# A change to a kernel

A Trainium2 kernel in Tile for eight cores. Each change is traced through the code before it is run; then its result is given, and at the end why.

## The inputs

From the reference program:

~~~python
D_MODEL = 1024
BATCH = 1
SEQ = 1024
DEPTH = 1
CHUNK = 64
D_MIX = D_MODEL
D_POOL = D_MIX // 2
POOL_WINDOWS = (2, 4, 8, 16)
N_POOL_GROUPS = len(POOL_WINDOWS)
POOL_GROUP = D_POOL // N_POOL_GROUPS
D_SGU = D_MIX - D_POOL
SGU_HEADS = 4
SGU_HEAD_DIM = D_SGU // SGU_HEADS
SGU_BLOCK = 128
D_IN = D_POOL + 2 * D_SGU
PEER_HEADS = 8
N_KEYS = 128
N_EXPERTS = N_KEYS * N_KEYS
PEER_TOPK = 16
D_QUERY = 256
D_HALF = D_QUERY // 2
PEER_TOKEN_BLOCK = 128
EPS = 1e-6
kernel_name = "hybrid_pool_sgu_peer_block"
_drawn_inputs = setup_float32
def setup_float32(seed: int = 0) -> dict:
    key = jax.random.key(0)
    ks = jax.random.split(key, 16)
    f32 = jnp.float32
    L, D = DEPTH, D_MODEL
    x = jax.random.normal(ks[0], (BATCH, SEQ, D), f32)
    norm1_g = 1.0 + 0.02 * jax.random.normal(ks[1], (L, D), f32)
    w_in = jax.random.normal(ks[2], (L, D, D_IN), f32) * D ** -0.5
    pool_w = jax.random.normal(ks[3], (L, N_POOL_GROUPS, POOL_GROUP, POOL_GROUP), f32) * POOL_GROUP ** -0.5
    pool_scale = 1.0 + 0.02 * jax.random.normal(ks[4], (L, D_POOL), f32)
    sgu_norm_g = 1.0 + 0.02 * jax.random.normal(ks[5], (L, D_SGU), f32)
    sgu_w = jax.random.normal(ks[6], (L, SGU_HEADS, SGU_BLOCK, SGU_BLOCK), f32) * SGU_BLOCK ** -0.5
    sgu_b = 1.0 + 0.02 * jax.random.normal(ks[7], (L, SGU_HEADS, SGU_BLOCK), f32)
    w_out = jax.random.normal(ks[8], (L, D_MIX, D), f32) * D_MIX ** -0.5
    norm2_g = 1.0 + 0.02 * jax.random.normal(ks[9], (L, D), f32)
    peer_wq = jax.random.normal(ks[10], (L, D, PEER_HEADS * D_QUERY), f32) * D ** -0.5
    peer_keys = jax.random.normal(ks[11], (L, 2, PEER_HEADS, N_KEYS, D_HALF), f32) * D_HALF ** -0.5
    peer_u = jax.random.normal(ks[12], (L, N_EXPERTS, D), f32) * D ** -0.5
    peer_v = jax.random.normal(ks[13], (L, N_EXPERTS, D), f32) * PEER_HEADS ** -0.5
    final_g = 1.0 + 0.02 * jax.random.normal(ks[14], (D,), f32)
    return {"x": x, "norm1_g": norm1_g, "w_in": w_in, "pool_w": pool_w,
            "pool_scale": pool_scale, "sgu_norm_g": sgu_norm_g, "sgu_w": sgu_w,
            "sgu_b": sgu_b, "w_out": w_out, "norm2_g": norm2_g, "peer_wq": peer_wq,
            "peer_keys": peer_keys, "peer_u": peer_u, "peer_v": peer_v,
            "final_g": final_g}
def setup_float32(seed=0):
    import zlib
    import numpy as np
    out = dict(_drawn_inputs(seed))
    spreads = {}
    factors = {'pool_scale': 11.663,
     'sgu_norm_g': 17.765,
     'sgu_b': 16.108,
     'norm2_g': 9.971,
     'final_g': 8.182}
    for name, (base, spread) in spreads.items():
        noise = np.random.default_rng([zlib.crc32(name.encode()), seed]).standard_normal(out[name].shape)
        drawn = base * np.exp(spread * noise) if base else spread * noise
        out[name] = __import__('jax').numpy.asarray(drawn.astype(out[name].dtype))
    for name, factor in factors.items():
        out[name] = (out[name] * factor).astype(out[name].dtype)
    return out
def setup_inputs():
    return {k: jnp.asarray(v).astype(jnp.bfloat16) for k, v in setup_float32(0).items()}
~~~

## The kernel

This version passes the check below. Parts that the changes do not touch are left out, as marked.

~~~python
from contextlib import ExitStack
import numpy as np
import ml_dtypes
import concourse.bass as bass
import concourse.tile as tile
from concourse import mybir
P = 128
ALL = [list(range(8))]
AF = mybir.ActivationFunctionType
OP = mybir.AluOpType
AX = mybir.AxisListType
F32 = mybir.dt.float32
BF = mybir.dt.bfloat16
I32 = mybir.dt.int32
NEG = -3.0e38
WINDOWS = (2, 4, 8, 16)
def input_shard_spec():
    c = ("core_a", "core_b", "hbm")
    return {"peer_wq": (None, None, c), "peer_keys": (None, None, c, None, None)}
def _bands():
    main = np.zeros((8, P, 4, P), np.float32)
    halo = np.zeros((8, 16, 4, 16), np.float32)
# ... lines 23 to 35 left out
def kernel(tc: tile.TileContext, ins: dict, outs: list) -> None:
# ... lines 37 to 46 left out
    iota_i_d = nc.inline_tensor(np.tile(np.arange(P, dtype=np.int32), (P, 1)), name="iotai_c")
    TB, GT = 16, 32
    NS = 32
    ND = P - NS
    iota_e_d = nc.inline_tensor(
        np.tile(np.repeat(np.arange(P, dtype=np.float32), TB), (P, 1)).astype(b16), name="iotae_c")
# ... lines 53 to 58 left out
    with (
        tc.sbuf_pool(name="mem", bufs=1) as mem,
        tc.psum_pool(name="ps", bufs=2) as pp,
    ):
        sizes = {F32: 4, I32: 4, BF: 2}
        cursor = {"E1": 152 * 1024, "L1": 168 * 1024, "G": 190 * 1024}
        limit = {"E1": 190 * 1024, "L1": 184 * 1024, "G": 212832}
        def at(off, shape, dt, name):
            return mem.tile(shape, dt, name=name, offset=off)
        def in_(region, shape, dt, name):
            n = int(np.prod(shape[1:])) * sizes[dt]
            off = cursor[region]
            cursor[region] = off + (n + 31) // 32 * 32
            assert cursor[region] <= limit[region], (region, name)
            return mem.tile(shape, dt, name=name, offset=off)
        x_own = in_("E1", [P, 1024], BF, "x_own")
        x_halo = in_("E1", [16, 1024], BF, "x_halo")
        ident = in_("G", [P, P], BF, "ident")
        w_in_s = at(114688, [P, 3, 8, 512], BF, "w_in_s")
        w_in_v = w_in.rearrange("(k p) (c n) -> p c k n", p=P, n=512)
        def load_w_in(c, k, n):
            nc.sync.dma_start(out=w_in_s[:, c, k:k + n, :], in_=w_in_v[:, c, k:k + n, :])
        vecs = in_("G", [24, P], BF, "vecs")
        load_w_in(2, 0, 2)
        nc.scalar.dma_start(out=ident[:], in_=ident_d[:, :])
        nc.scalar.dma_start(out=vecs[0:8, :], in_=ins["norm1_g"][0].rearrange("(a b) -> a b", b=P))
        nc.scalar.dma_start(out=vecs[8:16, :], in_=ins["norm2_g"][0].rearrange("(a b) -> a b", b=P))
        nc.scalar.dma_start(out=vecs[16:20, :], in_=ins["pool_scale"][0].rearrange("(a b) -> a b", b=P))
        nc.scalar.dma_start(out=vecs[20:24, :], in_=ins["sgu_norm_g"][0].rearrange("(a b) -> a b", b=P))
        pid = nc.sync.partition_id()
        nc.sync.dma_start(out=x_own[:], in_=x[bass.ds(pid * P, P), :])
        nc.sync.dma_start(out=x_halo[:], in_=x[bass.ds((pid * P + 1008) % 1024, 16), :])
        for k in range(2, 8, 2):
            load_w_in(2, k, 2)
        sgu_w = in_("E1", [P, 4, P], BF, "sgu_w")
        nc.sync.dma_start(out=sgu_w[:], in_=ins["sgu_w"][0].rearrange("h (a r) j -> (h a) r j", r=4))
        for k in range(0, 8, 2):
            load_w_in(0, k, 2)
        band = in_("E1", [P, 512], BF, "band")
        bhalo = in_("E1", [P, 64], BF, "bhalo")
        nc.gpsimd.memset(bhalo[:], 0.0)
        nc.sync.dma_start(out=band[:], in_=band_d[bass.ds(pid, 1), :, :].rearrange("a p f -> (a p) f"))
        nc.sync.dma_start(out=bhalo[0:16, :], in_=bhalo_d[bass.ds(pid, 1), :, :].rearrange("a p f -> (a p) f"))
        pool_w = in_("E1", [P, 4, P], BF, "pool_w")
        nc.sync.dma_start(out=pool_w[:], in_=ins["pool_w"][0].rearrange("g c d -> c g d"))
        for k in range(0, 8, 2):
            load_w_in(1, k, 2)
        sgu_b = in_("E1", [P, 512], BF, "sgu_b")
        nc.sync.dma_start(
            out=sgu_b[:], in_=ins["sgu_b"][0].rearrange("h i -> (h i)").unsqueeze(0).to_broadcast([P, 512]))
        w_out_s = at(139264, [P, 8, 1024], BF, "w_out_s")
        w_out_v = w_out.rearrange("(k p) n -> p k n", p=P)
        for n in range(2):
            for k in range(0, 8, 4):
                nc.sync.dma_start(out=w_out_s[:, k:k + 4, n * 512:(n + 1) * 512],
                                  in_=w_out_v[:, k:k + 4, n * 512:(n + 1) * 512])
        keys = at(106 * 1024, [P, 2, P], BF, "keys")
        nc.sync.dma_start(out=keys[:], in_=ins["peer_keys"][0, :, 0].rearrange("p k d -> k p d"))
        wq_s = at(96 * 1024, [P, 8, 256], BF, "wq_s")
        nc.sync.dma_start(out=wq_s[:], in_=wq.rearrange("(k p) n -> p k n", p=P))
        xs = in_("E1", [P, 1024], BF, "xs")
        u_v = u_tab.rearrange("(c i p) d -> c p i d", c=8, p=P)[bass.ds(pid, 1)].rearrange("c p i d -> (c p) i d")
        u_h = [at(16384 * n, [P, 8, 1024], BF, f"u_s{n}") for n in range(2)]
        EARLY = 6
        for i in range(0, EARLY, 2):
            nc.sync.dma_start(out=u_h[0][:, i:i + 2, :], in_=u_v[:, i:i + 2, :])
        nc.sync.dma_start(out=xs[ND:P, :], in_=ins["norm2_g"][0].unsqueeze(0).to_broadcast([NS, 1024]))
        iota_i = in_("G", [P, P], I32, "iota_i")
        mhalf = in_("G", [P, 1], F32, "mhalf")
        nc.gpsimd.memset(mhalf[:], -0.5)
        def rstd_of(ms, rows, nm, lo=0, eps=1e-6):
            r = in_("G", [P, 1], F32, nm + "_r")
            nc.gpsimd.tensor_scalar(r[lo:lo + rows, :], ms, eps, None, OP.add)
            nc.gpsimd.tensor_tensor(r[lo:lo + rows, :], r[lo:lo + rows, :], mhalf[lo:lo + rows, :], OP.pow)
            return r[lo:lo + rows, :]
        def keep_warm(n):
            for _ in range(n):
                pw = pp.tile([P, 512], F32, name="pw", tag="g")
                nc.tensor.matmul(pw[:], warm[:, 0:P], warm[:], start=True, stop=True)
        warm = in_("E1", [P, 512], BF, "warm")
        nc.vector.memset(warm[:], 0.0)
        wg = in_("E1", [P, 1], F32, "wg")
        nc.scalar.activation(wg[:], warm[:, 0:1], AF.Gelu_apprx_tanh)
        keep_warm(11)
        pt = pp.tile([P, 1024], BF, name="pt", tag="tr")
        nc.tensor.transpose(pt[:, 0:24], vecs[:], ident[0:24, 0:24])
        vcol = in_("G", [P, 24], F32, "vcol")
        nc.vector.tensor_copy(vcol[:], pt[:, 0:24])
        g1, g2, psc, gsg = vcol[:, 0:8], vcol[:, 8:16], vcol[:, 16:20], vcol[:, 20:24]
# ... lines 148 to 151 left out
        r1 = rstd_of(ss1[:, 0:1], P, "n1")
        r1h = in_("E1", [P, 1], F32, "r1h")
        nc.vector.memset(r1h[:], 0.0)
        nc.gpsimd.tensor_copy(r1h[0:16, :], rstd_of(ss1[0:16, 1:2], 16, "n1h"))
        xgT = in_("E1", [P, 8, 144], BF, "xgT")
        pt = pp.tile([P, 1024], BF, name="pt", tag="tr")
        for k in range(8):
            nc.tensor.transpose(pt[:, k * P:(k + 1) * P], x_own[:, k * P:(k + 1) * P], ident[:])
        for k in (0, 4):
            nc.vector.tensor_tensor(
                xgT[:, k:k + 4, 16:144], pt[:, k * P:(k + 4) * P].rearrange("p (k t) -> p k t", t=P),
                g1[:, k:k + 4].unsqueeze(2).to_broadcast([P, 4, P]), OP.mult)
        pt = pp.tile([P, 1024], BF, name="pt", tag="tr")
        for k in range(8):
            nc.tensor.transpose(pt[:, k * 16:(k + 1) * 16], x_halo[:, k * P:(k + 1) * P], ident[0:16, 0:16])
        nc.vector.tensor_tensor(
            xgT[:, :, 0:16], pt[:, 0:128].rearrange("p (k t) -> p k t", t=16),
            g1.unsqueeze(2).to_broadcast([P, 8, 16]), OP.mult)
        keep_warm(4)
        pa = pp.tile([P, 512], F32, name="pa", tag="a")
        pv = pp.tile([P, 512], F32, name="pv", tag="b")
        ph = pp.tile([P, 512], F32, name="ph", tag="b")
        pu = pp.tile([P, 512], F32, name="pu", tag="a")
        for c, pzs in ((2, (pv,)), (0, (pa, ph)), (1, (pu,))):
            for k in range(8):
                for pz in pzs:
                    lhs = xgT[:, k, 0:P] if pz is ph else xgT[:, k, 16:144]
                    nc.tensor.matmul(pz[:], lhs, w_in_s[:, c, k, :], start=k == 0, stop=k == 7)
        wsT = in_("E1", [P, 4, P], BF, "wsT")
        pt = pp.tile([P, 1024], BF, name="pt", tag="tr")
        for r in range(4):
            nc.tensor.transpose(pt[:, r * P:(r + 1) * P], sgu_w[:, r, :], ident[:])
        nc.vector.tensor_copy(wsT[:].rearrange("p h (a r) -> p r h a", r=4),
                              pt[:, 0:512].rearrange("p (r h a) -> p r h a", r=4, h=4))
        nc.vector.memset(wsT[64:128, :, 0:64], 0.0)
        vg = in_("E1", [P, 512], F32, "vg")
        nc.scalar.activation(vg[:], pv[:], AF.Gelu_apprx_tanh, scale=r1)
        st6 = in_("E1", [P, 6], F32, "st6")
        mv = in_("E1", [P, 2], F32, "mv")
        nc.vector.bn_stats(st6[:], vg[:])
        nc.vector.bn_aggr(mv[:], st6[:])
        rv = rstd_of(mv[:, 1:2], P, "nv")
        a_s = in_("E1", [P, 512], BF, "a_s")
        ah_s = in_("E1", [P, 512], BF, "ah_s")
        nc.scalar.activation(a_s[:], pa[:], AF.Copy, scale=r1)
        nc.vector.tensor_scalar(ah_s[:], ph[:], r1h[:], None, OP.mult)
        ug = in_("E1", [P, 512], BF, "ug")
        nc.scalar.activation(ug[:], pu[:], AF.Gelu_apprx_tanh, scale=r1)
        abT = in_("E1", [P, 8, P], BF, "abT")
        pd = pp.tile([P, 512], F32, name="pd", tag="a")
        for g in range(4):
            sl = slice(g * P, (g + 1) * P)
            nc.tensor.matmul(pd[:, sl], a_s[:, sl], band[:, sl], start=g == 0, stop=False)
        for g in range(4):
            nc.tensor.matmul(pd[:, g * P:g * P + 16], ah_s[:, g * P:(g + 1) * P], bhalo[:, g * 16:(g + 1) * 16],
                             start=False, stop=g == 3)
        keep_warm(3)
        dT = in_("E1", [P, 512], BF, "dT")
        nc.scalar.copy(dT[:], pd[:])
        py = pp.tile([P, 512], F32, name="py", tag="b")
        for g in range(4):
            sl = slice(g * P, (g + 1) * P)
            nc.tensor.matmul(py[:, sl], pool_w[:, g, :], dT[:, sl], start=True, stop=True)
        keep_warm(4)
        nc.vector.tensor_tensor(
            abT[:, 0:4, :], py[:].rearrange("p (g t) -> p g t", t=P),
            psc.unsqueeze(2).to_broadcast([P, 4, P]), OP.mult)
        vn = in_("E1", [P, 512], BF, "vn")
        nc.vector.tensor_scalar(vn[:], vg[:], mv[:, 0:1], rv, OP.subtract, OP.mult)
        uT = pp.tile([P, 1024], BF, name="pt", tag="tr")
        for h in range(4):
            nc.tensor.transpose(uT[:, h * P:(h + 1) * P], ug[:, h * P:(h + 1) * P], ident[:])
        pg = pp.tile([P, 512], F32, name="pg", tag="a")
        for h in range(4):
            sl = slice(h * P, (h + 1) * P)
            nc.tensor.matmul(pg[:, sl], vn[:, sl], wsT[:, h, :], start=True, stop=True)
        gt = in_("E1", [P, 512], F32, "gt")
        for h in range(4):
            sl = slice(h * P, (h + 1) * P)
            nc.vector.scalar_tensor_tensor(gt[:, sl], pg[:, sl], gsg[:, h:h + 1], sgu_b[:, sl], OP.mult, OP.add)
        nc.vector.tensor_tensor(abT[:, 4:8, :].rearrange("p h t -> p (h t)"), gt[:], uT[:, 0:512], OP.mult)
        h_s = in_("G", [P, 1024], F32, "h_s")
        ss2 = in_("E1", [P, 2], F32, "ss2")
        ph0 = pp.tile([P, 512], F32, name="ph0", tag="a")
        ph1 = pp.tile([P, 512], F32, name="ph1", tag="b")
        for n, phn in enumerate((ph0, ph1)):
            sl = slice(n * 512, (n + 1) * 512)
            nc.tensor.matmul(phn[:], ident[:], x_own[:, sl], start=True, stop=False)
            for k in range(8):
                nc.tensor.matmul(phn[:], abT[:, k, :], w_out_s[:, k, sl], start=False, stop=k == 7)
            nc.scalar.activation(junk[:, sl], phn[:], AF.Square, scale=1.0 / 32, accum_out=ss2[:, n:n + 1])
            nc.vector.tensor_copy(h_s[:, sl], phn[:])
            if n == 0:
                ms2 = in_("E1", [P, 1], F32, "ms2")
                nc.vector.tensor_scalar(ms2[:], ss2[:, 0:1], 1e-6, None, OP.add)
        r2 = rstd_of(ss2[:, 1:2], P, "n2", eps=ms2[:])
        xb = in_("E1", [P, 1024], BF, "xb")
        xbT = at(104 * 1024, [P, 8, P], BF, "xbT")
        pts = [pp.tile([P, 1024], BF, name="pt", tag="tr") for _ in range(2)]
        nc.vector.tensor_scalar(xb[:, 0:512], h_s[:, 0:512], r2, None, OP.mult)
        nc.scalar.activation(xb[:, 512:1024], ph1[:], AF.Copy, scale=r2)
        for k in range(8):
            nc.tensor.transpose(pts[k // 4][:, k % 4 * P:(k % 4 + 1) * P], xb[:, k * P:(k + 1) * P], ident[:])
        nc.vector.tensor_tensor(
            xbT[:, 0:4, :], pts[0][:, 0:512].rearrange("p (k t) -> p k t", t=P),
            g2[:, 0:4].unsqueeze(2).to_broadcast([P, 4, P]), OP.mult)
        nc.vector.tensor_tensor(xbT[:, 4, :], pts[1][:, 0:P], g2[:, 4:5].to_broadcast([P, P]), OP.mult)
        for k in range(1, 4):
            nc.scalar.activation(xbT[:, 4 + k, :], pts[1][:, k * P:(k + 1) * P], AF.Copy, scale=g2[:, 4 + k:5 + k])
        xs_d = tc.dram_tile([NS, 1024], BF, name="xs_d")
        xall = at(65536, [P, 8, 8, P], BF, "xall")
        Gsb = [at((96 + 8 * c) * 1024, [P, 8, 16, GT], BF, f"Gs{c}") for c in range(2)]
        Gr = [at((80 + 8 * c) * 1024, [P, 8, 16, GT], BF, f"Gr{c}") for c in range(2)]
        fin = in_("L1", [P, 1024], BF, "fin")
        lT = in_("G", [P, 3, P], BF, "lT")
        sel = in_("G", [P, 8, P], BF, "sel")
        fg = in_("G", [P, 1024], BF, "fg")
        v_s = at(112 * 1024, [P, 16, 1024], BF, "v_s")
# ... lines 270 to 272 left out
        pt = pp.tile([P, 1024], BF, name="pt", tag="tr")
        for j in range(2):
            nc.tensor.transpose(pt[:, j * P:(j + 1) * P], keys[:, j, :], ident[:])
        nc.vector.tensor_copy(keysT[:].rearrange("p a b -> p (a b)"), pt[:, 0:256])
        wqT = at(107 * 1024, [P, 2, 8, P], BF, "wqT")
        for p in range(2):
            pt = pp.tile([P, 1024], BF, name="pt", tag="tr")
            for k in range(8):
                nc.tensor.transpose(pt[:, k * P:(k + 1) * P], wq_s[:, k, p * P:(p + 1) * P], ident[:])
            eng = nc.scalar.copy if p else nc.vector.tensor_copy
            eng(wqT[:, p].rearrange("p k d -> p (k d)"), pt[:])
        wk = at(100 * 1024, [P, 8, 256], BF, "wk")
        for k2 in range(4):
            pk = pp.tile([P, 2, 256], F32, name="pk", tag="a" if k2 % 2 else "b")
            for k in range(2):
                for p in range(2):
                    nc.tensor.matmul(pk[:, k, p * P:(p + 1) * P], wqT[:, p, k2 * 2 + k, :], keysT[:, p, :],
                                     start=True, stop=True)
            eng = nc.scalar.copy if k2 % 2 else nc.vector.tensor_copy
            eng(wk[:, k2 * 2:k2 * 2 + 2, :], pk[:])
        uT_s = at(32 * 1024, [P, 8, 2048], BF, "uT_s")
        def u_transpose(i):
            pt = pp.tile([P, 1024], BF, name="pt", tag="tr")
            for k in range(8):
                nc.tensor.transpose(pt[:, k * P:(k + 1) * P], u_h[i // 8][:, i % 8, k * P:(k + 1) * P], ident[:])
            eng = nc.scalar.copy if i % 3 else nc.vector.tensor_copy
            eng(uT_s[:, :, i * P:(i + 1) * P], pt[:].rearrange("p (k e) -> p k e", e=P))
        for i in range(EARLY):
            u_transpose(i)
        with tc.collective(replica_groups=ALL, shared_outs=[xall[:], lT[:], Gr[0][:], Gr[1][:]], sems=4) as cc:
            sems = list(cc.sems)
            inc = cc.remote_dma_broadcast_einops(
                xall[:].rearrange("p r k t -> p r (k t)"), xbT[:].rearrange("p k t -> p (k t)"),
                remote_sem=sems[0], repeat="R p f -> S p R f")
            cc.wait_inc(sems[0], inc, acquire=[xall[:]])
            nc.gpsimd.tensor_tensor(xs[ND:P, :], xb[ND:P, :], xs[ND:P, :], OP.mult)
            def after_exchange(dst):
                nc.gpsimd.tensor_copy(dst, xall[0:1, 0:dst.shape[1], 0, 0:2])
            after_exchange(iota_i[0:1, 0:4].rearrange("p (a b) -> p a b", b=2).bitcast(BF)[:, :, 0:2])
            after_exchange(u_h[0][0:1, EARLY:8:2, 0:2])
            after_exchange(u_h[1][0:1, 0:8:2, 0:2])
            after_exchange(iota_e[0:1, 0:1, 0:2])
            after_exchange(v_s[0:1, 0:16:4, 0:2])
            after_exchange(sel[0:1, 0:1, 0:2])
            after_exchange(fg[0:1, 0:2].unsqueeze(1))
            nc.sync.dma_start(out=xs_d[:, :], in_=xs[ND:P, :])
            nc.sync.dma_start(out=iota_i[:], in_=iota_i_d[:, :])
            for i in range(EARLY, 16, 2):
                nc.sync.dma_start(out=u_h[i // 8][:, i % 8:i % 8 + 2, :], in_=u_v[:, i:i + 2, :])
            nc.sync.dma_start(out=iota_e[:].rearrange("p a b -> p (a b)"), in_=iota_e_d[:, :])
            for i in range(0, 16, 4):
                nc.sync.dma_start(out=v_s[:, i:i + 4, :], in_=v_v[:, i:i + 4, :])
            nc.sync.dma_start(out=sel[:].rearrange("p a b -> p (a b)"), in_=sel_d[:, :])
            nc.sync.dma_start(out=fg[:], in_=ins["final_g"][:].unsqueeze(0).to_broadcast([P, 1024]))
            sc = at(156 * 1024, [P, 16, P], F32, "sc")
            s2b = [in_("L1", [P, P], F32, f"s2_{n}") for n in range(2)]
            t16 = in_("L1", [P, 8, 2, 16], F32, "t16")
            for q4 in range(4):
                pq = pp.tile([P, 512], F32, name="pq", tag="a" if q4 % 2 else "b")
                for r in range(2):
                    for k in range(8):
                        nc.tensor.matmul(pq[:, r * 256:(r + 1) * 256], xall[:, q4 * 2 + r, k, :], wk[:, k, :],
                                         start=k == 0, stop=k == 7)
                nc.vector.scalar_tensor_tensor(
                    sc[:, q4 * 4:(q4 + 1) * 4, :].bitcast(I32), pq[:].bitcast(I32).rearrange("p (a b) -> p a b", b=P),
                    -128, iota_i[:].unsqueeze(1).to_broadcast([P, 4, P]), OP.bitwise_and, OP.bitwise_or)
                for j in range(4):
                    hp = q4 * 4 + j
                    h, p = hp // 2, hp % 2
                    s2 = s2b[j % 2]
                    nc.vector.max(t16[:, h, p, 0:8], sc[:, hp, :])
                    nc.vector.match_replace(s2[:], t16[:, h, p, 0:8], sc[:, hp, :], NEG)
                    nc.vector.max(t16[:, h, p, 8:16], s2[:])
            for i in range(EARLY, 16):
                u_transpose(i)
            k2b = [in_("L1", [P, 54], F32, f"k2_{n}") for n in range(2)]
            ii = in_("L1", [P, 8, 2, 16], I32, "ii")
# ... lines 350 to 390 left out
            pt = pp.tile([P, 1024], BF, name="pt", tag="tr")
# ... lines 392 to 395 left out
            inc = cc.remote_dma_broadcast_einops(
                lT[:].rearrange("p a t -> p (a t)"), lTs[:].rearrange("p a t -> p (a t)"),
                remote_sem=sems[1], rearrange="R (S k) f -> S (R k) f")
            cc.wait_inc(sems[1], inc, acquire=[lT[:]])
            act_h = [at(16384 * n, [P, 8, 8, ND], BF, f"act{n}") for n in range(2)]
            def u_block(b):
                i, hf = b // 2, b % 2
                pz = pp.tile([P, 512], F32, name="pz", tag="a" if hf else "b")
                for k in range(8):
                    nc.tensor.matmul(pz[:, 0:4 * ND], uT_s[:, k, i * P:(i + 1) * P],
                                     xall[:, hf * 4:hf * 4 + 4, k, 0:ND], start=k == 0, stop=k == 7)
                nc.scalar.activation(act_h[i // 8][:, i % 8, hf * 4:hf * 4 + 4, :],
                                     pz[:, 0:4 * ND].rearrange("p (r t) -> p r t", t=ND), AF.Gelu_apprx_tanh)
# ... lines 409 to 413 left out
            def gate_hots(g, parts=(0, 1, 2)):
# ... lines 415 to 417 left out
                A, B = AB[g]
                def bc(j):
                    return lT[:, j, g * TB:(g + 1) * TB].unsqueeze(1).to_broadcast([P, P, TB])
                if 0 in parts:
# ... lines 422 to 426 left out
            def gate_sums(g, half):
                A, B = AB[g]
                c, o = g // 2, g % 2 * TB
                if o == 0 and half == 0:
                    Gs[c] = Gsb[c] if c < 2 else at(96 * 1024, [P, 8, 16, GT], BF, "Gs2")
                for t4 in range(half * TB // 2, (half + 1) * TB // 2, 4):
                    pgm = pp.tile([P, 4, P], F32, name="pgm", tag="g")
                    for t in range(4):
                        nc.tensor.matmul(pgm[:, t, :], B[:, :, t4 + t], A[:, :, t4 + t], start=True, stop=True)
                    nc.scalar.copy(
                        Gs[c][:].rearrange("p s i t -> p (s i) t")[:, :, o + t4:o + t4 + 4],
                        pgm[:].rearrange("p t f -> p f t"))
            def send_gates(cc, sem, c):
                inc = cc.remote_dma_broadcast_einops(
                    Gr[c][:].rearrange("p r i t -> p r (i t)"), Gs[c][:].rearrange("p s i t -> p s (i t)"),
                    remote_sem=sem, rearrange="R p S f -> S p R f")
                cc.wait_inc(sem, inc, acquire=[Gr[c][:]])
            idx = in_("G", [P, NS], I32, "idx")
            dots = in_("G", [P, NS], F32, "dots")
            act_s = in_("G", [P, NS], F32, "act_s")
            coef = in_("G", [P, NS], BF, "coef")
            ysp = pp.tile([P, 8, 64], F32, name="ysp", tag="tr")
# ... lines 449 to 454 left out
            UG, VR = {}, {}
            gone = set()
            def row(kind, t, held):
                off = free[kind].pop(0)
                held[t] = (at(off * 1024, [P, 1024], BF, f"{kind}r{t}"), off)
                return held[t][0]
            def release(kind, held, t):
                freed.append((kind, held[t][1]))
            def fetch_x(t):
                if t < NS:
                    nc.sync.dma_start(out=xq[t % 4][:].rearrange("(q r) d -> q r d", r=32)[:, 0, :],
                                      in_=xs_d[t:t + 1, :].to_broadcast([4, 1024]))
            freed = []
            def fetch(upto):
                while True:
                    if len(VR) <= min(upto, NS - 1) and free["v"]:
# ... lines 471 to 482 left out
                freed.clear()
            def tick(t):
                if 0 <= t - 2 < NS:
                    e = slice(t - 2, t - 1)
# ... lines 487 to 513 left out
            W = {}
            def weigh(s, n):
                if n == 0:
                    W[s] = at((144 + 4 * (s % 2)) * 1024, [P, 16, 8, 16], BF, f"W{s}")
                c, o = s * 16 // GT, s * 16 % GT
                isl = slice(n * 8, (n + 1) * 8)
                nc.vector.tensor_tensor(
                    W[s][:, isl], act_h[n][:, :, :, s * 16:(s + 1) * 16],
                    Gr[c][:, :, isl, o:o + 16].rearrange("p r i t -> p i r t"), OP.mult)
            u_plan = {0: [lambda: gate_hots(0), lambda: gate_hots(1)],
# ... lines 524 to 527 left out
                      11: [lambda: gate_sums(3, 0)], 12: [lambda: gate_sums(3, 1)],
                      14: [lambda: weigh(0, 0), lambda: send_gates(cc, sems[3], 1)]}
            u_ticks = {b: 1 for b in range(2, 16)}
            nt = 0
# ... lines 532 to 542 left out
            free["u"] += [40, 42, 44]
            free["v"] += [46]
        Gr += [at(32 * 1024, [P, 8, 16, GT], BF, "Gr2")]
        Yr = [at((48 + 2 * s) * 1024, [P, 1024], BF, f"Yr{s}") for s in range(5)]
        Yr5 = [at((58 + n) * 1024, [P, 512], BF, f"Yr5{n}") for n in range(2)]
        fall = at(64 * 1024, [P, 8, 1024], BF, "fall")
        with tc.collective(
                replica_groups=ALL, sems=12,
                shared_outs=[fall[:], Gr[2][:]] + [y[:] for y in Yr + Yr5]) as cc:
            sems = list(cc.sems)
            def finish_quarter(q):
                lo = q * 32
                rows = slice(lo, lo + 32)
                if q == 3:
                    yT = at(162 * 1024, [P, 8, P], BF, "yT")
                    nc.vector.memset(yT[:], 0.0)
                    nc.vector.tensor_copy(yT[:, :, ND:P], ysp[:, :, 0:NS])
                    yield
                    f0 = pp.tile([P, 1024], BF, name="pt", tag="tr")
                    for k in range(8):
                        nc.tensor.transpose(f0[:, k * P:(k + 1) * P], yT[:, k, :], ident[:])
                    f0, f1 = f0[:, 0:512], f0[:, 512:1024]
                else:
                    f0 = pp.tile([P, 512], F32, name="f0", tag="g")
                    f1 = pp.tile([P, 512], F32, name="f1", tag="g")
                for e in range(2 if q < 3 else 0):
                    for n, fn in enumerate((f0, f1)):
                        if (q, e) != (2, 1):
                            nc.tensor.matmul(fn[:], sel[:, 2 * q + e, :], Yr[2 * q + e][:, n * 512:(n + 1) * 512],
                                             start=e == 0, stop=e == 1)
                if q != 2:
                    yield
                fs = in_("G", [P, 2], F32, f"fs{q}")
                ft = in_("G", [P, 1], F32, f"ft{q}")
                fj = at(184 * 1024, [P, 1024], BF, f"fj{q}")
                for n, fn in enumerate((f0, f1)):
                    sl = slice(n * 512, (n + 1) * 512)
                    if q == 2:
                        nc.tensor.matmul(fn[:], sel[:, 5, :], Yr5[n][:], start=False, stop=True)
                    nc.vector.tensor_tensor(h_s[rows, sl], fn[rows, :], h_s[rows, sl], OP.add)
                    nc.scalar.activation(fj[rows, sl], h_s[rows, sl], AF.Square, scale=1.0 / 32,
                                         accum_out=fs[rows, n:n + 1])
                    if n == 0:
                        nc.vector.tensor_scalar(ft[rows, :], fs[rows, 0:1], 1e-6, None, OP.add)
                yield
                r3 = rstd_of(fs[rows, 1:2], 32, f"nf{q}", lo=lo, eps=ft[rows, :])
                yield
                nc.vector.scalar_tensor_tensor(fin[rows, :], h_s[rows, :], r3, fg[rows, :], OP.mult, OP.mult)
                inc = cc.remote_dma_broadcast_einops(
                    fall[rows, :, :], fin[rows, :], remote_sem=sems[7 + q], repeat="R p f -> S p R f")
                cc.wait_inc(sems[7 + q], inc, acquire=[fall[rows, :, :]])
                yield
                nc.sync.dma_start(
                    out=out[0].rearrange("(r p) d -> p r d", r=8)[rows, :, :], in_=fall[rows, :, :])
            YS = {}
            def send_partial(s):
                inc = cc.remote_dma_broadcast_einops(
                    Yr[s][:], YS[s][:], remote_sem=sems[1 + s], rearrange="R (S a) d -> S (R a) d")
                cc.wait_inc(sems[1 + s], inc, acquire=[Yr[s][:]])
            fin_at = {11: 0, 19: 1, 20: 3}
            running = []
            Y = {}
            for vb in range(24):
# ... lines 606 to 610 left out
                if vb == 12:
                    send_gates(cc, sems[0], 2)
                if vb == 0:
                    tick(nt)
# ... lines 615 to 631 left out
                if qd == 0:
                    Y[s] = (pp.tile([P, 512], F32, name="y0", tag="a"), pp.tile([P, 512], F32, name="y1", tag="b"))
                y0, y1 = Y[s]
                if s < 5:
                    work = [(i, n) for i in range(qd * 4, qd * 4 + 4) for n in range(2)]
                else:
                    work = [(i, n) for n in range(2) for i in range(16)][qd * 8:qd * 8 + 8]
                for i, n in work:
                    nc.tensor.matmul((y0, y1)[n][:], W[s][:, i].rearrange("p r t -> p (r t)"),
                                     v_s[:, i, n * 512:(n + 1) * 512], start=i == 0, stop=i == 15)
                if s == 5 and qd % 2 == 1:
                    n = qd // 2
                    sl = slice(n * 512, (n + 1) * 512)
                    if n == 0:
                        YS[5] = at(188 * 1024, [P, 1024], BF, "Ys5")
                    nc.scalar.copy(YS[5][:, sl], Y[5][n][:])
                    inc = cc.remote_dma_broadcast_einops(
                        Yr5[n][:], YS[5][:, sl], remote_sem=sems[(6, 11)[n]], rearrange="R (S a) d -> S (R a) d")
                    cc.wait_inc(sems[(6, 11)[n]], inc, acquire=[Yr5[n][:]])
                if qd == 3 and s < 5:
                    Ys = at((186 + 2 * (s % 2)) * 1024, [P, 1024], BF, f"Ys{s}")
                    nc.scalar.copy(Ys[:, 0:512], y0[:])
                    nc.scalar.copy(Ys[:, 512:1024], y1[:])
                    YS[s] = Ys
            while nt < NS + 4:
                tick(nt)
# ... lines 658 to 665 left out
~~~

## The check

Each version is built for the chip and then run in the instruction-level simulator with its race detector on. The run must end, and the outputs must be finite and agree with the reference within bounds. A version can fail by a data race, a semaphore race, a deadlock, NaN or inf, wrong values, a read of memory that it has not written, or a refusal by the build. The simulator fills memory that was never written with NaN and refuses most reads of bytes that still belong to an earlier tile. Tile gives a tile its slot at its first write; tiles of one tag take their slots in the order in which the code first writes them, while other ready work may be reordered; a deadlock over slots is found when the kernel is built.

## Change 1, to the kernel above

~~~diff
--- before.py
+++ after.py
@@ -76,11 +76,13 @@
         ident = in_("G", [P, P], BF, "ident")
         w_in_s = at(114688, [P, 3, 8, 512], BF, "w_in_s")
         w_in_v = w_in.rearrange("(k p) (c n) -> p c k n", p=P, n=512)
-        def load_w_in(c, k, n):
-            nc.sync.dma_start(out=w_in_s[:, c, k:k + n, :], in_=w_in_v[:, c, k:k + n, :])
+        def load_w_in(c, k, n, eng=nc.sync):
+            eng.dma_start(out=w_in_s[:, c, k:k + n, :], in_=w_in_v[:, c, k:k + n, :])
         vecs = in_("G", [24, P], BF, "vecs")
         load_w_in(2, 0, 2)
+        load_w_in(2, 2, 2)
         nc.scalar.dma_start(out=ident[:], in_=ident_d[:, :])
+        load_w_in(2, 4, 2, nc.scalar)
         nc.scalar.dma_start(out=vecs[0:8, :], in_=ins["norm1_g"][0].rearrange("(a b) -> a b", b=P))
         nc.scalar.dma_start(out=vecs[8:16, :], in_=ins["norm2_g"][0].rearrange("(a b) -> a b", b=P))
         nc.scalar.dma_start(out=vecs[16:20, :], in_=ins["pool_scale"][0].rearrange("(a b) -> a b", b=P))
@@ -88,8 +90,7 @@
         pid = nc.sync.partition_id()
         nc.sync.dma_start(out=x_own[:], in_=x[bass.ds(pid * P, P), :])
         nc.sync.dma_start(out=x_halo[:], in_=x[bass.ds((pid * P + 1008) % 1024, 16), :])
-        for k in range(2, 8, 2):
-            load_w_in(2, k, 2)
+        load_w_in(2, 6, 2)
         sgu_w = in_("E1", [P, 4, P], BF, "sgu_w")
         nc.sync.dma_start(out=sgu_w[:], in_=ins["sgu_w"][0].rearrange("h (a r) j -> (h a) r j", r=4))
         for k in range(0, 8, 2):
@@ -108,10 +109,9 @@
             out=sgu_b[:], in_=ins["sgu_b"][0].rearrange("h i -> (h i)").unsqueeze(0).to_broadcast([P, 512]))
         w_out_s = at(139264, [P, 8, 1024], BF, "w_out_s")
         w_out_v = w_out.rearrange("(k p) n -> p k n", p=P)
-        for n in range(2):
-            for k in range(0, 8, 4):
-                nc.sync.dma_start(out=w_out_s[:, k:k + 4, n * 512:(n + 1) * 512],
-                                  in_=w_out_v[:, k:k + 4, n * 512:(n + 1) * 512])
+        for n, k, m in ((0, 0, 4), (0, 4, 4), (1, 0, 4), (1, 4, 2), (1, 6, 2)):
+            nc.sync.dma_start(out=w_out_s[:, k:k + m, n * 512:(n + 1) * 512],
+                              in_=w_out_v[:, k:k + m, n * 512:(n + 1) * 512])
         keys = at(106 * 1024, [P, 2, P], BF, "keys")
         nc.sync.dma_start(out=keys[:], in_=ins["peer_keys"][0, :, 0].rearrange("p k d -> k p d"))
         wq_s = at(96 * 1024, [P, 8, 256], BF, "wq_s")
@@ -119,11 +119,12 @@
         xs = in_("E1", [P, 1024], BF, "xs")
         u_v = u_tab.rearrange("(c i p) d -> c p i d", c=8, p=P)[bass.ds(pid, 1)].rearrange("c p i d -> (c p) i d")
         u_h = [at(16384 * n, [P, 8, 1024], BF, f"u_s{n}") for n in range(2)]
-        EARLY = 6
+        iota_i = in_("G", [P, P], I32, "iota_i")
+        EARLY = 4
         for i in range(0, EARLY, 2):
             nc.sync.dma_start(out=u_h[0][:, i:i + 2, :], in_=u_v[:, i:i + 2, :])
+        nc.sync.dma_start(out=iota_i[:], in_=iota_i_d[:, :])
         nc.sync.dma_start(out=xs[ND:P, :], in_=ins["norm2_g"][0].unsqueeze(0).to_broadcast([NS, 1024]))
-        iota_i = in_("G", [P, P], I32, "iota_i")
         mhalf = in_("G", [P, 1], F32, "mhalf")
         nc.gpsimd.memset(mhalf[:], -0.5)
         def rstd_of(ms, rows, nm, lo=0, eps=1e-6):
@@ -167,7 +168,7 @@
         nc.vector.tensor_tensor(
             xgT[:, :, 0:16], pt[:, 0:128].rearrange("p (k t) -> p k t", t=16),
             g1.unsqueeze(2).to_broadcast([P, 8, 16]), OP.mult)
-        keep_warm(4)
+        keep_warm(2)
         pa = pp.tile([P, 512], F32, name="pa", tag="a")
         pv = pp.tile([P, 512], F32, name="pv", tag="b")
         ph = pp.tile([P, 512], F32, name="ph", tag="b")
@@ -191,6 +192,16 @@
         nc.vector.bn_stats(st6[:], vg[:])
         nc.vector.bn_aggr(mv[:], st6[:])
         rv = rstd_of(mv[:, 1:2], P, "nv")
+        vn = in_("E1", [P, 512], BF, "vn")
+        nc.vector.tensor_scalar(vn[:], vg[:], mv[:, 0:1], rv, OP.subtract, OP.mult)
+        pg = pp.tile([P, 512], F32, name="pg", tag="g")
+        for h in range(4):
+            sl = slice(h * P, (h + 1) * P)
+            nc.tensor.matmul(pg[:, sl], vn[:, sl], wsT[:, h, :], start=True, stop=True)
+        gt = in_("E1", [P, 512], F32, "gt")
+        for h in range(4):
+            sl = slice(h * P, (h + 1) * P)
+            nc.vector.scalar_tensor_tensor(gt[:, sl], pg[:, sl], gsg[:, h:h + 1], sgu_b[:, sl], OP.mult, OP.add)
         a_s = in_("E1", [P, 512], BF, "a_s")
         ah_s = in_("E1", [P, 512], BF, "ah_s")
         nc.scalar.activation(a_s[:], pa[:], AF.Copy, scale=r1)
@@ -205,30 +216,18 @@
         for g in range(4):
             nc.tensor.matmul(pd[:, g * P:g * P + 16], ah_s[:, g * P:(g + 1) * P], bhalo[:, g * 16:(g + 1) * 16],
                              start=False, stop=g == 3)
-        keep_warm(3)
         dT = in_("E1", [P, 512], BF, "dT")
         nc.scalar.copy(dT[:], pd[:])
         py = pp.tile([P, 512], F32, name="py", tag="b")
         for g in range(4):
             sl = slice(g * P, (g + 1) * P)
             nc.tensor.matmul(py[:, sl], pool_w[:, g, :], dT[:, sl], start=True, stop=True)
-        keep_warm(4)
         nc.vector.tensor_tensor(
             abT[:, 0:4, :], py[:].rearrange("p (g t) -> p g t", t=P),
             psc.unsqueeze(2).to_broadcast([P, 4, P]), OP.mult)
-        vn = in_("E1", [P, 512], BF, "vn")
-        nc.vector.tensor_scalar(vn[:], vg[:], mv[:, 0:1], rv, OP.subtract, OP.mult)
         uT = pp.tile([P, 1024], BF, name="pt", tag="tr")
         for h in range(4):
             nc.tensor.transpose(uT[:, h * P:(h + 1) * P], ug[:, h * P:(h + 1) * P], ident[:])
-        pg = pp.tile([P, 512], F32, name="pg", tag="a")
-        for h in range(4):
-            sl = slice(h * P, (h + 1) * P)
-            nc.tensor.matmul(pg[:, sl], vn[:, sl], wsT[:, h, :], start=True, stop=True)
-        gt = in_("E1", [P, 512], F32, "gt")
-        for h in range(4):
-            sl = slice(h * P, (h + 1) * P)
-            nc.vector.scalar_tensor_tensor(gt[:, sl], pg[:, sl], gsg[:, h:h + 1], sgu_b[:, sl], OP.mult, OP.add)
         nc.vector.tensor_tensor(abT[:, 4:8, :].rearrange("p h t -> p (h t)"), gt[:], uT[:, 0:512], OP.mult)
         h_s = in_("G", [P, 1024], F32, "h_s")
         ss2 = in_("E1", [P, 2], F32, "ss2")
@@ -247,17 +246,18 @@
         r2 = rstd_of(ss2[:, 1:2], P, "n2", eps=ms2[:])
         xb = in_("E1", [P, 1024], BF, "xb")
         xbT = at(104 * 1024, [P, 8, P], BF, "xbT")
-        pts = [pp.tile([P, 1024], BF, name="pt", tag="tr") for _ in range(2)]
+        pts = [pp.tile([P, 1024], BF, name="pt", tag=tag) for tag in ("tr", "tr", "g")]
         nc.vector.tensor_scalar(xb[:, 0:512], h_s[:, 0:512], r2, None, OP.mult)
         nc.scalar.activation(xb[:, 512:1024], ph1[:], AF.Copy, scale=r2)
-        for k in range(8):
-            nc.tensor.transpose(pts[k // 4][:, k % 4 * P:(k % 4 + 1) * P], xb[:, k * P:(k + 1) * P], ident[:])
-        nc.vector.tensor_tensor(
-            xbT[:, 0:4, :], pts[0][:, 0:512].rearrange("p (k t) -> p k t", t=P),
-            g2[:, 0:4].unsqueeze(2).to_broadcast([P, 4, P]), OP.mult)
-        nc.vector.tensor_tensor(xbT[:, 4, :], pts[1][:, 0:P], g2[:, 4:5].to_broadcast([P, P]), OP.mult)
-        for k in range(1, 4):
-            nc.scalar.activation(xbT[:, 4 + k, :], pts[1][:, k * P:(k + 1) * P], AF.Copy, scale=g2[:, 4 + k:5 + k])
+        for pt, ks in ((pts[0], (0, 1, 2)), (pts[1], (5, 6, 7)), (pts[2], (3, 4))):
+            for n, k in enumerate(ks):
+                nc.tensor.transpose(pt[:, n * P:(n + 1) * P], xb[:, k * P:(k + 1) * P], ident[:])
+        for pt, k, n in ((pts[0], 0, 3), (pts[2], 3, 2)):
+            nc.vector.tensor_tensor(
+                xbT[:, k:k + n, :], pt[:, 0:n * P].rearrange("p (k t) -> p k t", t=P),
+                g2[:, k:k + n].unsqueeze(2).to_broadcast([P, n, P]), OP.mult)
+        for n in range(3):
+            nc.scalar.activation(xbT[:, 5 + n, :], pts[1][:, n * P:(n + 1) * P], AF.Copy, scale=g2[:, 5 + n:6 + n])
         xs_d = tc.dram_tile([NS, 1024], BF, name="xs_d")
         xall = at(65536, [P, 8, 8, P], BF, "xall")
         Gsb = [at((96 + 8 * c) * 1024, [P, 8, 16, GT], BF, f"Gs{c}") for c in range(2)]
@@ -297,7 +297,7 @@
                 nc.tensor.transpose(pt[:, k * P:(k + 1) * P], u_h[i // 8][:, i % 8, k * P:(k + 1) * P], ident[:])
             eng = nc.scalar.copy if i % 3 else nc.vector.tensor_copy
             eng(uT_s[:, :, i * P:(i + 1) * P], pt[:].rearrange("p (k e) -> p k e", e=P))
-        for i in range(EARLY):
+        for i in range(2):
             u_transpose(i)
         with tc.collective(replica_groups=ALL, shared_outs=[xall[:], lT[:], Gr[0][:], Gr[1][:]], sems=4) as cc:
             sems = list(cc.sems)
@@ -308,7 +308,6 @@
             nc.gpsimd.tensor_tensor(xs[ND:P, :], xb[ND:P, :], xs[ND:P, :], OP.mult)
             def after_exchange(dst):
                 nc.gpsimd.tensor_copy(dst, xall[0:1, 0:dst.shape[1], 0, 0:2])
-            after_exchange(iota_i[0:1, 0:4].rearrange("p (a b) -> p a b", b=2).bitcast(BF)[:, :, 0:2])
             after_exchange(u_h[0][0:1, EARLY:8:2, 0:2])
             after_exchange(u_h[1][0:1, 0:8:2, 0:2])
             after_exchange(iota_e[0:1, 0:1, 0:2])
@@ -316,7 +315,6 @@
             after_exchange(sel[0:1, 0:1, 0:2])
             after_exchange(fg[0:1, 0:2].unsqueeze(1))
             nc.sync.dma_start(out=xs_d[:, :], in_=xs[ND:P, :])
-            nc.sync.dma_start(out=iota_i[:], in_=iota_i_d[:, :])
             for i in range(EARLY, 16, 2):
                 nc.sync.dma_start(out=u_h[i // 8][:, i % 8:i % 8 + 2, :], in_=u_v[:, i:i + 2, :])
             nc.sync.dma_start(out=iota_e[:].rearrange("p a b -> p (a b)"), in_=iota_e_d[:, :])
@@ -328,6 +326,8 @@
             s2b = [in_("L1", [P, P], F32, f"s2_{n}") for n in range(2)]
             t16 = in_("L1", [P, 8, 2, 16], F32, "t16")
             for q4 in range(4):
+                for i in range(2 + q4, min(EARLY, 3 + q4)):
+                    u_transpose(i)
                 pq = pp.tile([P, 512], F32, name="pq", tag="a" if q4 % 2 else "b")
                 for r in range(2):
                     for k in range(8):
@@ -543,12 +543,12 @@
             free["u"] += [40, 42, 44]
             free["v"] += [46]
         Gr += [at(32 * 1024, [P, 8, 16, GT], BF, "Gr2")]
-        Yr = [at((48 + 2 * s) * 1024, [P, 1024], BF, f"Yr{s}") for s in range(5)]
-        Yr5 = [at((58 + n) * 1024, [P, 512], BF, f"Yr5{n}") for n in range(2)]
+        Yr = at(48 * 1024, [ND, 1024], BF, "Yr")
+        Yh = [at((186 + 2 * n) * 1024, [P, 1024], BF, f"Yh{n}") for n in range(2)]
         fall = at(64 * 1024, [P, 8, 1024], BF, "fall")
         with tc.collective(
-                replica_groups=ALL, sems=12,
-                shared_outs=[fall[:], Gr[2][:]] + [y[:] for y in Yr + Yr5]) as cc:
+                replica_groups=ALL, sems=12, shared_ins=[y[:] for y in Yh],
+                shared_outs=[fall[:], Gr[2][:], Yr[:]]) as cc:
             sems = list(cc.sems)
             def finish_quarter(q):
                 lo = q * 32
@@ -563,13 +563,7 @@
                         nc.tensor.transpose(f0[:, k * P:(k + 1) * P], yT[:, k, :], ident[:])
                     f0, f1 = f0[:, 0:512], f0[:, 512:1024]
                 else:
-                    f0 = pp.tile([P, 512], F32, name="f0", tag="g")
-                    f1 = pp.tile([P, 512], F32, name="f1", tag="g")
-                for e in range(2 if q < 3 else 0):
-                    for n, fn in enumerate((f0, f1)):
-                        if (q, e) != (2, 1):
-                            nc.tensor.matmul(fn[:], sel[:, 2 * q + e, :], Yr[2 * q + e][:, n * 512:(n + 1) * 512],
-                                             start=e == 0, stop=e == 1)
+                    f0, f1 = Yr[rows, 0:512], Yr[rows, 512:1024]
                 if q != 2:
                     yield
                 fs = in_("G", [P, 2], F32, f"fs{q}")
@@ -577,9 +571,7 @@
                 fj = at(184 * 1024, [P, 1024], BF, f"fj{q}")
                 for n, fn in enumerate((f0, f1)):
                     sl = slice(n * 512, (n + 1) * 512)
-                    if q == 2:
-                        nc.tensor.matmul(fn[:], sel[:, 5, :], Yr5[n][:], start=False, stop=True)
-                    nc.vector.tensor_tensor(h_s[rows, sl], fn[rows, :], h_s[rows, sl], OP.add)
+                    nc.vector.tensor_tensor(h_s[rows, sl], fn[rows] if q == 3 else fn, h_s[rows, sl], OP.add)
                     nc.scalar.activation(fj[rows, sl], h_s[rows, sl], AF.Square, scale=1.0 / 32,
                                          accum_out=fs[rows, n:n + 1])
                     if n == 0:
@@ -597,8 +589,8 @@
             YS = {}
             def send_partial(s):
                 inc = cc.remote_dma_broadcast_einops(
-                    Yr[s][:], YS[s][:], remote_sem=sems[1 + s], rearrange="R (S a) d -> S (R a) d")
-                cc.wait_inc(sems[1 + s], inc, acquire=[Yr[s][:]])
+                    Yr[s * 16:(s + 1) * 16, :], YS[s][:], remote_sem=sems[1 + s], reduce="R (S a) d -> S a d", op=OP.add)
+                cc.wait_inc(sems[1 + s], inc, acquire=[Yr[s * 16:(s + 1) * 16, :]])
             fin_at = {11: 0, 19: 1, 20: 3}
             running = []
             Y = {}
@@ -643,13 +635,13 @@
                     n = qd // 2
                     sl = slice(n * 512, (n + 1) * 512)
                     if n == 0:
-                        YS[5] = at(188 * 1024, [P, 1024], BF, "Ys5")
+                        YS[5] = Yh[1]
                     nc.scalar.copy(YS[5][:, sl], Y[5][n][:])
                     inc = cc.remote_dma_broadcast_einops(
-                        Yr5[n][:], YS[5][:, sl], remote_sem=sems[(6, 11)[n]], rearrange="R (S a) d -> S (R a) d")
-                    cc.wait_inc(sems[(6, 11)[n]], inc, acquire=[Yr5[n][:]])
+                        Yr[80:96, sl], YS[5][:, sl], remote_sem=sems[(6, 11)[n]], reduce="R (S a) d -> S a d", op=OP.add)
+                    cc.wait_inc(sems[(6, 11)[n]], inc, acquire=[Yr[80:96, sl]])
                 if qd == 3 and s < 5:
-                    Ys = at((186 + 2 * (s % 2)) * 1024, [P, 1024], BF, f"Ys{s}")
+                    Ys = Yh[s % 2]
                     nc.scalar.copy(Ys[:, 0:512], y0[:])
                     nc.scalar.copy(Ys[:, 512:1024], y1[:])
                     YS[s] = Ys
~~~

### Trace

1. Hunks in the diff's order.
   - `load_w_in` gains `eng`; the loads of chunk 2 are spread over sync and scalar.
   - The `w_out_s` loads become five pieces.
   - `iota_i` is placed and loaded early; `EARLY` goes from 6 to 4.
   - Fewer `keep_warm` calls; `vn`, `pg`, `gt` move up, with `pg` now under tag "g".
   - `pts` becomes three tiles (tr, tr, g), with regrouped transposes.
   - Two u transposes stay before the exchange; i = 2 and 3 enter the `q4` loop.
   - `Yr`/`Yr5` become one [96, 1024] bf16 tile; `Yh`, two tiles at 186 and 188 KiB, become `shared_ins`.
   - `finish_quarter` reads `Yr` directly; the sends use `reduce=..., op=OP.add`; the `Ys` tiles become `Yh[s % 2]`.

2. Is chunk 2 of `w_in_s` loaded whole? The calls are k = 0, 2, 4, 6, each two wide, so all eight k are written once. Chunks 0 and 1 are untouched. `w_out_s` gets n=0: 0..4, 4..8 and n=1: 0..4, 4..6, 6..8, which is complete and disjoint. Scalar and sync are both HWDGE queues, so the moved load is legal there.

3. Is `iota_i` written before its reader? `nc.sync.dma_start(out=iota_i[:], in_=iota_i_d[:, :])` now precedes the collective, and the `scalar_tensor_tensor` in the `q4` loop is its printed reader. The removed `after_exchange` write only delayed the old DMA. Nothing else printed touches those bytes.

4. Does every i get a u transpose, and its data? Loads before the exchange: i = 0, 2, giving rows 0..3. Later loads: range(4, 16, 2). The gate `u_h[0][0:1, 4:8:2, 0:2]` has shape [1, 2, 2], and its source `xall[0:1, 0:2, 0, 0:2]` has the same. Transposes: 0 and 1 early; q4=0 gives range(2, 3) = 2; q4=1 gives range(3, 4) = 3; q4=2 gives range(4, 4) and q4=3 gives range(5, 4), both empty; then 4..15. All sixteen occur once, each after its load by the tile's dependence.

5. Does the moved `pg` find a free slot and written operands? Tag "g" held only `pw` tiles, whose matmuls have no reader, so its two slots free themselves. `vn` needs `vg`, `mv`, `rv`; `wsT` is copied and its corner cleared above. `gt` needs `sgu_b`, loaded long before. Tag "a" is now pa, pu, pd, ph0: `pd` follows the read of `pa` by `a_s`, and `ph0` follows the read of `pu` by `ug`. But the first writes are pv, pa, ph, pu, so each of a and b holds two tiles at once, matching bufs=2. `py` takes the slot of `pv`, read by `vg`. No cycle among these.

6. Could PE order make a cycle out of the early `pg`? The `pg` matmuls wait for `vn`, which waits for ScalarE's `vg`, VectorE's statistics and GpSimd's `rv`. None of these waits for `pd` or a later PE instruction. That order closes.

7. The third `pts` tile: 1024 bf16 is 2 KiB, one bank. First writes: pts[0] takes the slot of the `wsT` transpose, pts[1] that of `uT` after `abT` reads it, pts[2] a "g" slot. Columns: pts[0] holds k 0, 1, 2; pts[1] holds 5, 6, 7; pts[2] holds 3, 4. VectorE writes xbT 0:3 and 3:5, ScalarE writes 5, 6, 7 with `g2[:, 5 + n:6 + n]`. All eight are correct. ScalarE and VectorE read different banks.

8. Region space: the moved E1 tiles keep their sizes, so the cursor at `xb` is unchanged. `iota_i` keeps its place in G. Nothing grows.

9. `finish_quarter` for q = 0, 1, 2 takes `Yr[rows, 0:512]`; rows end at 96 = ND, inside the tile. The add has two SBUF inputs, both from partition `lo`, so the same quadrant; this meets the Vector rule in the Trainium skill. For q=3, `fn[rows]` is a PSUM slice and `h_s` is SBUF, one PSUM input. Shapes [32, 512] agree.

10. Row mapping of the reduction: block s goes to rows 16s..16s+15. s=0 gives 0..15, s=2 gives 32..47, s=5 gives 80..95 in two column halves on sems 6 and 11. With (S a) = 128 and S = 8, a = 16, so the shapes match. Each destination region has one wait with an `acquire` of those bytes. The sum is over eight bf16 partials; a modest rounding step is added, not a gross error.

11. What does the reduction read? The old form sent each core's `YS[s]` into a private block of the receiver, and PE summed with `sel`. Now all eight cores' partials meet in one destination, and the sources are declared `shared_ins=[y[:] for y in Yh]`. That declaration means peers read this core's `Yh`. Concurrent accumulating pushes would lose additions by the Trainium skill's DMA page, so a read of all sources by the receiver is the consistent reading.

12. When is a source overwritten? s=0 fills `Yh[0]` at vb=3, s=2 fills `Yh[0]` again at vb=11, s=4 at vb=19; s=1, 3, 5 use `Yh[1]`. Which wait says that the seven peers have finished reading block 0 before `nc.scalar.copy(Ys[:, 0:512], y0[:])` of s=2? The only printed wait is `cc.wait_inc(sems[1 + s], inc, acquire=[Yr[s * 16:(s + 1) * 16, :]])`. It acquires the local destination, not `Yh`. A core's own destination being complete shows that its own reads of the peers are done, not that the peers have read it.

13. Did the old code need this? The old `Ys` tile was read only by the core's own DMA, whose completion the tile release tracked locally. The new tile outlives each s and has foreign readers. PE's work on s=2 gives time, but elapsed time is no order. The calls at vb 4..11 (partly left out) might carry a wait, but none is printed that names `Yh`.

14. Weighing: loads, transposes, PSUM tags and shapes close. The one open access is ScalarE's second write of `Yh[0]` against peers' reads of the first partial; whether the collective itself orders it is not printed. The forecast is a data race there, with a sizeable chance that the collective's own signals order it.

Verdict before the run: it fails with a data race (chance of passing: 46 in 100).

### Result

The version failed with a data race.

~~~text
concourse.bass_interp.WorkerRaceCondition: Worker process crashed during simulation: 1 (exit code 1), 2 (exit code 1), 3 (exit code 1), 4 (exit code 1), 5 (exit code 1), 6 (exit code 1), 7 (exit code 1), 8 (exit code 1)
Worker 1 raised bass_rust.RaceCondition: Multi-core race on Yh0_1567: prior op issued by core 0, current op issued by core 6 (detected on core 0)
READ(Yh0_1567) without proper synchronization with prior op WRITE(Yh0_1567) which is core 0 Activation instruction #114, but this READ is only synchronized with core 0 Activation instructions through #97.
Prior Instruction I-1736 : ACT TensorCopy wait:S[PE_88]>=812 out=[dt.bfloat16@Yh0_1567_set:[[1024, 128], [1, 512]]] in=[dt.float32@y0_1629_set:[[512, 128], [1, 512]]]  update:S[Activation_88]++1 layer=timed_kernel
Current Instruction I-1760 :  PL RemoteDMABroadcastHostgenTriggerAnt wait:S[monotonic_255]>=R[Pool_monotonic_255_cnt] out=[dt.bfloat16@Yr_1566_set:[[1024, 16], [1, 1024]]] in=[dt.bfloat16@Yh0_1567_set:[[1024, 128], [1, 1024]]] contiguous_bytes=2048 remote_sem=106 remote_sem_name=collective_5_88 local_sem_update=SyncUpdate(sync_type='semaphore', id=127, ant_name='DMAHOSTGEN2_88', update_mode='sem-add-imm', update_value=16, update_reg=None) src_stride_d=4194304 src_stride_i=262144 src_stride_j=0 dst_stride_s=0 dst_stride_i=262144 dst_stride_j=0 dim_i=16 dim_j=1 dst_shared=False cce=1 cce_dtype=6 [cut]
Prior Instruction Traceback:
File "kernel.py", line 645, in kernel
nc.scalar.copy(Ys[:, 0:512], y0[:])
Current Instruction Traceback:
File "kernel.py", line 616, in kernel
send_partial(s - 1)
File "kernel.py", line 591, in send_partial
inc = cc.remote_dma_broadcast_einops(
~~~

## Trying a fix

Core 6's reducing broadcast I-1760 reads core 0's Yh0, while it is ordered only after core 0's Activation #97; #114, I-1736, copies y0 into Yh0 later. With `reduce=`, every receiver pulls from all eight sources. Its local dependence on its own Yh says nothing of a peer's copy, and these copies come after the collective has begun. The change from `rearrange=` to `reduce=` set this off. Each pull needs word that all sources are filled, so a push from the filled source with a blocking wait supplies it; its 256 columns straddle both copies. The same slip sits in both halves of block 5. Moreover, the peers' reads must finish before Yh is rewritten, yet `acquire=` names Yr; `acquire_for_writing=` can name the source.

~~~diff
--- before.py
+++ after.py
@@ -547,7 +547,8 @@
         Yh = [at((186 + 2 * n) * 1024, [P, 1024], BF, f"Yh{n}") for n in range(2)]
         fall = at(64 * 1024, [P, 8, 1024], BF, "fall")
+        filled = at(50 * 1024, [P, 7, 256], BF, "filled")
         with tc.collective(
-                replica_groups=ALL, sems=12, shared_ins=[y[:] for y in Yh],
-                shared_outs=[fall[:], Gr[2][:], Yr[:]]) as cc:
+                replica_groups=ALL, sems=19, shared_ins=[y[:] for y in Yh],
+                shared_outs=[fall[:], Gr[2][:], Yr[:], filled[:]]) as cc:
             sems = list(cc.sems)
             def finish_quarter(q):
@@ -588,8 +589,13 @@
                     out=out[0].rearrange("(r p) d -> p r d", r=8)[rows, :, :], in_=fall[rows, :, :])
             YS = {}
+            def pull_sum(j, dst, src, mark, sem):
+                inc = cc.remote_dma_broadcast_einops(
+                    filled[:, j, :], mark, remote_sem=sems[12 + j], rearrange="R (S a) d -> S (R a) d")
+                cc.wait_inc(sems[12 + j], inc, acquire=[filled[:, j, :]], block_collective=True)
+                inc = cc.remote_dma_broadcast_einops(
+                    dst, src, remote_sem=sem, reduce="R (S a) d -> S a d", op=OP.add)
+                cc.wait_inc(sem, inc, acquire_for_writing=[src])
             def send_partial(s):
-                inc = cc.remote_dma_broadcast_einops(
-                    Yr[s * 16:(s + 1) * 16, :], YS[s][:], remote_sem=sems[1 + s], reduce="R (S a) d -> S a d", op=OP.add)
-                cc.wait_inc(sems[1 + s], inc, acquire=[Yr[s * 16:(s + 1) * 16, :]])
+                pull_sum(s, Yr[s * 16:(s + 1) * 16, :], YS[s][:], YS[s][:, 384:640], sems[1 + s])
             fin_at = {11: 0, 19: 1, 20: 3}
             running = []
@@ -638,7 +644,5 @@
                         YS[5] = Yh[1]
                     nc.scalar.copy(YS[5][:, sl], Y[5][n][:])
-                    inc = cc.remote_dma_broadcast_einops(
-                        Yr[80:96, sl], YS[5][:, sl], remote_sem=sems[(6, 11)[n]], reduce="R (S a) d -> S a d", op=OP.add)
-                    cc.wait_inc(sems[(6, 11)[n]], inc, acquire=[Yr[80:96, sl]])
+                    pull_sum(5 + n, Yr[80:96, sl], YS[5][:, sl], YS[5][:, n * 512:n * 512 + 256], sems[(6, 11)[n]])
                 if qd == 3 and s < 5:
                     Ys = Yh[s % 2]
~~~

Each push reads the filled Yh, and its blocking wait stands on Pool before the pull, so all eight fills precede every read; later fills wait for the peers' reads. Every core sends its mark before it waits, so no cycle is expected. The seven marks take 3584 bytes from 50 KiB, where the old Yr tiles lay. New risks are nineteen semaphores, a push whose source is also in `shared_ins`, and a hidden fault in the local tracking of Yr. Chance of passing: 66 in 100.

The patched version passed the check.

The run confirms that a mark from each filled source, followed by a blocking wait, orders the pulls; the patched version was not run on a chip. The patch cures the fault and keeps the reduction. `acquire_for_writing=[src]` was not tested alone. Each blocking wait also holds this collective's later sends, signals and waits on Pool. "Straddle both copies" holds for `384:640` only; block 5 uses one mark per half.

## Why change 1 failed

The rule, from the message and from how a `reduce=` broadcast works: a pull must be ordered after every peer's write of its source. Before the change the kernel pushed its partials: each core sent its own `Ys{s}`, so local order held the send behind the copy, and the receiver's wait on `Yr[s]` covered the arrival. No core read a peer's `Ys`.

On a chip too nothing in the printed code orders core 6's pull behind core 0's copy, so it can read a source that is not yet filled.

The trace in hindsight. The forecast of a data race was right, by a partly wrong cause. Step 11 decided it: peers read `Yh`. Steps 12 to 14 then turned to the rewrite, while the message names a write of `Yh0_1567` followed by a foreign read.

Step 12 is false where it takes the count for "A core's own destination being complete": the `remote_sem` of a reduce counts peers' reads of this core's source. Step 14 is false in "The one open access is ScalarE's second write": a peer's read before the write was open too.

The rewrite needed order as well, since the printed `acquire` did not name `Yh`. The patched version mends both at once, so no run shows the rewrite hazard by itself. The earlier hunks are in the patched version unchanged, and it passed.

To carry over. When a push (`rearrange=`) becomes a `reduce=` pull from a tile written inside the collective, check what orders each peer's write of its source before the other cores' reads, and those reads before the next write; a default `wait_inc` that acquires only the destination does neither by itself.
